# A change to a kernel

A Trainium2 kernel in Tile for eight cores. Each change is traced through the code before it is run; then its result is given, and at the end why.

## The inputs

From the reference program:

~~~python
D_MODEL = 2048
BATCH = 1
SEQ = 256
DEPTH = 1
POOL_WIDTH = D_MODEL // 2
POOL_WINDOWS = (2, 4, 8, 16)
POOL_GROUP = POOL_WIDTH // len(POOL_WINDOWS)
LRU_WIDTH = D_MODEL // 2
LRU_HEADS = 8
LRU_HEAD_DIM = LRU_WIDTH // LRU_HEADS
CONV_WIDTH = 4
LRU_C = 8.0
MIX_WIDTH = POOL_WIDTH + LRU_WIDTH
IN_PROJ_WIDTH = POOL_WIDTH + 2 * LRU_WIDTH
PEER_HEADS = 8
PEER_N_KEYS = 128
PEER_N_EXPERTS = PEER_N_KEYS * PEER_N_KEYS
PEER_D_KEY = 256
PEER_HALF = PEER_D_KEY // 2
PEER_TOPK = 16
PEER_CHUNK = 128
EPS = 1e-6
CHUNK = 64
Q_BLOCK = 128
SB_HEADS = 8
SB_HEAD_DIM = 128
D_SB = SB_HEADS * SB_HEAD_DIM
D_CONV = D_MODEL // 2
CONV_WIDTH_2 = 31
D_FF = 4 * D_MODEL
IN_SPLITS = (D_SB, D_SB, D_SB, D_CONV, D_CONV, D_MODEL, D_MODEL)
D_IN = sum(IN_SPLITS)
_drawn_inputs = setup_float32
def setup_float32(seed=0):
    out = dict(first_inputs(seed))
    for name, value in second_inputs(seed + 1).items():
        if name != "x":
            out[name + "_2"] = value
    return out
def setup_float32(seed=0):
    import zlib
    import numpy as np
    out = dict(_drawn_inputs(seed))
    spreads = {}
    factors = {'pool_b': 3.428,
     'gate_a_b': 22.026,
     'gate_x_b': 21.4,
     'g_pre_mix_2': 3.081,
     'g_conv_ln_2': 46.533,
     'b_conv_ln_2': 44.447,
     'g_post_mix_2': 10.321,
     'g_pre_mlp_2': 32.573,
     'g_post_mlp_2': 62.31,
     'b_in_2': 4.02,
     'b_dw_2': 5.443}
    for name, (base, spread) in spreads.items():
        noise = np.random.default_rng([zlib.crc32(name.encode()), seed]).standard_normal(out[name].shape)
        drawn = base * np.exp(spread * noise) if base else spread * noise
        out[name] = __import__('jax').numpy.asarray(drawn.astype(out[name].dtype))
    for name, factor in factors.items():
        out[name] = (out[name] * factor).astype(out[name].dtype)
    return out
def setup_inputs():
    return {k: jnp.asarray(v).astype(jnp.bfloat16) for k, v in setup_float32(0).items()}
~~~

## The kernel

This version passes the check below.

~~~python
import numpy as np
import ml_dtypes
from concourse import mybir
import concourse.bass as bass
from concourse.kernels.custom_comms import mesh
AX = ("core_a", "core_b", "hbm")
PAIR = ("core_a", "core_b")
RG = [list(range(8))]
ACT = mybir.ActivationFunctionType
ALU = mybir.AluOpType
BF = mybir.dt.bfloat16
F32 = mybir.dt.float32
HF = mybir.dt.float16
U32 = mybir.dt.uint32
D = 2048
S = 256
EPS = 1e-6
def input_shard_spec():
    return {
        "pool_w": (None, PAIR, None, "hbm"),
        "pool_b": (None, PAIR, "hbm"),
        "pool_scale": (None, AX),
        "conv_w": (None, None, AX),
        "conv_b": (None, AX),
        "gate_a_w": (None, AX, None, None),
        "gate_a_b": (None, AX, None),
        "gate_x_w": (None, AX, None, None),
        "gate_x_b": (None, AX, None),
        "lru_lambda": (None, AX),
        "peer_wq": (None, None, AX),
        "peer_keys1": (None, AX, None, None),
        "peer_keys2": (None, AX, None, None),
        "peer_u": (None, AX, None),
        "peer_v": (None, AX, None),
        "w_dw_2": (None, None, AX),
        "b_dw_2": (None, AX),
        "g_conv_ln_2": (None, AX),
        "b_conv_ln_2": (None, AX),
        "w_sb_out_2": (None, None, AX),
        "w_conv_out_2": (None, None, AX),
        "w_o_2": (None, AX, None),
        "w_up_2": (None, None, AX),
        "w_down_2": (None, AX, None),
    }
def _const_pack():
    p = np.arange(128)[:, None]
    f = np.arange(128)[None, :]
    ident = (p == f).astype(np.float32)
    iota = np.broadcast_to(f, (128, 128)).astype(np.float32)
    lt = (p < f).astype(np.float32)
    gt = (p > f).astype(np.float32)
    return np.concatenate([ident, iota, lt, gt], axis=1).astype(ml_dtypes.bfloat16)
def _pool_pack():
    out = np.zeros((8, 256, 256), np.float32)
    s0 = np.arange(256)[:, None]
    s1 = np.arange(256)[None, :]
    for c in range(8):
        w = 2 << (c // 2)
        m = ((s1 - s0) >= 0) & ((s1 - s0) < w)
        out[c] = m / np.minimum(s1 + 1, w) - (s0 == s1)
    return out.astype(np.float16)
def kernel(tc, ins, outs):
    nc = tc.nc
    out = outs[0]
    cpack = nc.inline_tensor(_const_pack(), name="cpack")
    ppack = nc.inline_tensor(_pool_pack(), name="ppack")
    pid = nc.sync.partition_id()
    def bc(ap, dim, n):
        a = ap.unsqueeze(dim)
        shp = list(a.shape)
        shp[dim] = n
        return a.to_broadcast(shp)
    from contextlib import ExitStack
    with ExitStack() as ctx:
        wp = ctx.enter_context(tc.tile_pool(name="wp", bufs=1))
        kp = ctx.enter_context(tc.tile_pool(name="kp", bufs=1))
        xp = ctx.enter_context(tc.tile_pool(name="xp", bufs=2))
        psp = ctx.enter_context(tc.tile_pool(name="psp", bufs=4, space=bass.MemoryType.PSUM))
        pst = ctx.enter_context(tc.tile_pool(name="pst", bufs=3, space=bass.MemoryType.PSUM))
        pss = ctx.enter_context(tc.tile_pool(name="pss", bufs=1, space=bass.MemoryType.PSUM))
        def wu(shape, dt=BF):
            return wp.tile(shape, dt, name="wu", tag="wu", bufs=17)
        def wv2(shape, dt=BF):
            return wp.tile(shape, dt, name="wv", tag="wv", bufs=16)
        def wx(shape, dt=BF):
            return wp.tile(shape, dt, name="wx", tag="wx", bufs=4)
        def b8(shape, dt=BF):
            return kp.tile(shape, dt, name="b8", tag="b8", bufs=6)
        class Arena:
            def __init__(self):
                self.t, self.o = None, 2048
            def __call__(self, shape, dt=F32):
                n = int(np.prod(shape[1:]))
                w = n if dt == F32 else (n + 1) // 2
                if self.o + w > 2048:
                    self.t, self.o = b8([128, 2048], F32), 0
                v = self.t[0:shape[0], self.o:self.o + w]
                self.o += w
                if dt != F32:
                    v = v.bitcast(dt)
                if len(shape) == 3:
                    v = v.rearrange("p (a b) -> p a b", a=shape[1])
                return v
        def kt(shape, dt=BF, name="k"):
            return kp.tile(shape, dt, name=name)
        def mm_ps(shape=(128, 512), dt=F32):
            return psp.tile(list(shape), dt, name="mm", tag="mm")
        def tr_ps(shape, dt=BF):
            return pst.tile(list(shape), dt, name="tr", tag="tr")
        def sm_ps(shape, dt=F32):
            return pss.tile(list(shape), dt, name="sm", tag="sm")
        NOSYNC = mybir.DependencyInfo(mybir.DependencyClass.NoSync, mybir.DependencyReason.DATA)
        SYNC = mybir.DependencyInfo(mybir.DependencyClass.Sync, mybir.DependencyReason.DATA)
        last = {}
        def pin(i):
            e = str(i.ins.engine)
            if e in last:
                tc.add_manual_dep(i.ins, last[e], NOSYNC, reason="order")
            last[e] = i.ins.name
            return i
        def mmul(*a, **k):
            return pin(nc.tensor.matmul(*a, **k))
        def tpose(*a, **k):
            return pin(nc.tensor.transpose(*a, **k))
        def act(*a, **k):
            return pin(nc.scalar.activation(*a, **k))
        def acopy(*a, **k):
            return pin(nc.scalar.copy(*a, **k))
        def table(name):
            pin(nc.scalar.preload_act_table_set(name))
        NLE, EXPT, GELU = "natural_log_exp_and_others", "exp_and_others", "gelu_apprx_tanh_and_others"
        flip = [0]
        def evac(o, i):
            flip[0] ^= 1
            if flip[0]:
                nc.vector.tensor_copy(o, i)
            else:
                acopy(o, i)
        wq_hist = []
        wlim = [1 << 30]
        gate = [None]
        def wdma(o, i):
            ins_ = pin(nc.sync.dma_start(out=o, in_=i))
            n = int(np.prod(o.shape[1:])) * 2
            tot = 0
            for prev, pn in reversed(wq_hist):
                if tot + pn > wlim[0]:
                    tc.add_manual_dep(ins_.ins, prev.ins.name, SYNC, reason="throttle")
                    break
                tot += pn
            if gate[0] is not None:
                tc.add_manual_dep(ins_.ins, gate[0], SYNC, reason="gate")
            wq_hist.append((ins_, n))
            return ins_
        xn = [wx([128, D]) for t in range(2)]
        for t in range(2):
            nc.sync.dma_start(out=xn[t][:], in_=ins["x"][0, t * 128:(t + 1) * 128, :])
        stG = kt([16, 128], name="stG")
        nc.scalar.dma_start(out=stG[:], in_=ins["norm1_g"].rearrange("l (k p) -> (l k) p", p=128))
        table(NLE)
        cst = kt([128, 512], name="cst")
        nc.scalar.dma_start(out=cst[:], in_=cpack[:, :])
        ident = cst[:, 0:128]
        iota = cst[:, 128:256]
        mlt = cst[:, 256:384]
        identh = kt([128, 128], HF, name="identh")
        nc.vector.tensor_copy(identh[:], ident)
        onesb = kt([128, 128], name="onesb")
        nc.vector.memset(onesb[:], 1.0)
        epst = kt([128, 1], F32, name="epst")
        nc.vector.memset(epst[:], EPS)
        stA = kt([22, 128], name="stA")
        row = 0
        def ld(src, n):
            nonlocal row
            nc.gpsimd.dma_start(out=stA[row:row + n, :], in_=src)
            r = row
            row += n
            return r
        r_cw = ld(ins["conv_w"].rearrange("l k p -> (l k) p"), 4)
        r_cb = ld(ins["conv_b"][:, :], 1)
        r_ga = ld(ins["gate_a_b"].rearrange("l g p -> (l g) p"), 1)
        r_gx = ld(ins["gate_x_b"].rearrange("l g p -> (l g) p"), 1)
        r_lm = ld(ins["lru_lambda"][:, :], 1)
        r_pb = ld(ins["pool_b"].rearrange("l g p -> (l g) p"), 1)
        r_psc = ld(ins["pool_scale"][:, :], 1)
        r_bdw = ld(ins["b_dw_2"][:, :], 1)
        r_gln = ld(ins["g_conv_ln_2"][:, :], 1)
        r_bln = ld(ins["b_conv_ln_2"][:, :], 1)
        r_bin = row
        gpid = nc.gpsimd.partition_id()
        ld(ins["b_in_2"][:, 0:5120].rearrange("l (j n) -> (l j) n", n=1024)[:, bass.ds(gpid * 128, 128)], 5)
        for j in range(2):
            ld(ins["b_in_2"][:, bass.ds(gpid * 256 + 5120 + 2048 * j, 256)].rearrange("l (k p) -> (l k) p", p=128), 2)
        gaw = kt([128, 2, 128], name="gaw")
        nc.gpsimd.dma_start(out=gaw[:, 0, :], in_=ins["gate_a_w"][0, 0, :, :])
        nc.gpsimd.dma_start(out=gaw[:, 1, :], in_=ins["gate_x_w"][0, 0, :, :])
        pA = kt([128, 2, 256], HF, name="pA")
        nc.gpsimd.dma_start(out=pA[:], in_=ppack.rearrange("c (t p) s -> p (c t) s", p=128)[:, bass.ds(gpid * 2, 2), :])
        plw = kt([128, 2, 128], name="plw")
        nc.gpsimd.dma_start(out=plw[:], in_=ins["pool_w"].rearrange("l g (t p) j -> p (l g t) j", p=128))
        xo = wx([32, D])
        nc.gpsimd.dma_start(out=xo[:], in_=ins["x"].rearrange("b s d -> (b s) d")[bass.ds(gpid * 32, 32), :])
        stB = kt([127, 128], name="stB")
        for j, nm in enumerate(["norm2_g", "norm_f_g", "g_pre_mix_2", "g_post_mix_2", "g_pre_mlp_2", "g_post_mlp_2"]):
            src = ins[nm]
            src = src.rearrange("(k p) -> k p", p=128) if len(src.shape) == 1 else src.rearrange("l (k p) -> (l k) p", p=128)
            nc.gpsimd.dma_start(out=stB[16 * j:16 * j + 16, :], in_=src)
        nc.gpsimd.dma_start(out=stB[96:127, :], in_=ins["w_dw_2"].rearrange("l k p -> (l k) p"))
        kk = kt([128, 2, 128], name="kk")
        nc.gpsimd.dma_start(out=kk[:, 0, :], in_=ins["peer_keys1"][0, 0, :, :])
        nc.gpsimd.dma_start(out=kk[:, 1, :], in_=ins["peer_keys2"][0, 0, :, :])
        win = [wu([128, 4, 512]) for _ in range(4)]
        wv = ins["w_in"].rearrange("l (k p) n -> p (l k) n", p=128)
        poff = nc.sync.snap((pid // 2) * 256)
        for g in range(4):
            ks = slice(4 * g, 4 * g + 4)
            wdma(win[g][:, :, 256:384], wv[:, ks, bass.ds(pid * 128 + 1024, 128)])
        for g in range(4):
            ks = slice(4 * g, 4 * g + 4)
            wdma(win[g][:, :, 384:512], wv[:, ks, bass.ds(pid * 128 + 2048, 128)])
        for g in range(4):
            ks = slice(4 * g, 4 * g + 4)
            wdma(win[g][:, :, 0:256], wv[:, ks, bass.ds(poff, 256)])
        class Quarters:
            def __init__(self, view, nk):
                self.view, self.nk, self.t = view, nk, {}
            def load(self, c):
                for i in range(self.nk // 2):
                    w = wv2([128, 2, 512])
                    wdma(w[:], self.view[:, 2 * i:2 * i + 2, 512 * c:512 * c + 512])
                    self.t[c, i] = w
            def tile(self, k, d):
                return self.t[d // 4, k // 2][:, k % 2, (d % 4) * 128:(d % 4 + 1) * 128]
        wov = ins["w_out"].rearrange("l (h k p) n -> p (l h) k n", h=2, p=128)
        wout = []
        for c in range(4):
            w = wv2([128, 2, 512])
            wdma(w[:], wov[:, :, bass.ds(pid, 1), 512 * c:512 * c + 512].rearrange("p h k n -> p (h k) n"))
            wout.append(w)
        wlim[0] = 6144
        uraw = []
        for i in range(16):
            if i == 6:
                wqv = ins["peer_wq"].rearrange("l (k p) n -> p (l k) n", p=128)
                wqs = []
                for g in range(2):
                    w = wx([128, 8, 256])
                    wdma(w[:], wqv[:, 8 * g:8 * g + 8, :])
                    wqs.append(w)
            pr = []
            for h in range(2):
                w = wv2([128, 1024])
                wdma(w[:], ins["peer_u"][0, i * 128:(i + 1) * 128, h * 1024:(h + 1) * 1024])
                pr.append(w)
            uraw.append(pr)
        def dcol(pair, d):
            return pair[d // 8][:, (d % 8) * 128:(d % 8 + 1) * 128]
        ones_f = kt([128, 128], F32, name="ones_f")
        nc.vector.memset(ones_f[:], 1.0)
        ones_c = kt([8, 128], F32, name="ones_c")
        nc.vector.memset(ones_c[:], 1.0 / 1024)
        iota8 = kt([128, 128, 8], name="iota8")
        nc.gpsimd.tensor_copy(iota8[:], bc(iota, 2, 8))
        ltri_f = kt([128, 128], F32, name="ltri_f")
        nc.vector.tensor_copy(ltri_f[:], cst[:, 384:512])
        def small_t(st_, n, name):
            pv = kt([128, n], F32, name=name)
            ps = tr_ps([128, n])
            tpose(ps[:], st_[:], ident[0:n, 0:n])
            nc.vector.tensor_copy(pv[:], ps[:])
            return pv
        pvG = small_t(stG, 16, "pvG")
        zT = b8([128, 16, S], HF)
        rss = []
        for t in range(2):
            junk = b8([128, D])
            ssq = xp.tile([128, 1], F32, name="ssq")
            act(junk[:], xn[t][:], ACT.Square, accum_out=ssq[:])
            ms = xp.tile([128, 1], F32, name="ms0")
            act(ms[:], ssq[:], ACT.Ln, bias=epst[:], scale=1.0 / D)
            rs = xp.tile([128, 1], F32, name="rs0")
            act(rs[:], ms[:], ACT.Exp, scale=-0.5)
            rss.append(rs)
        for t in range(2):
            zn = b8([128, D], HF)
            nc.vector.tensor_scalar(zn[:], xn[t][:], rss[t][:], None, ALU.mult)
            tk = slice(t * 128, (t + 1) * 128)
            for g in range(2):
                ps = tr_ps([128, 8, 128], HF)
                for k in range(8):
                    c = 8 * g + k
                    tpose(ps[:, k, :], zn[:, c * 128:(c + 1) * 128], identh[:])
                n = 4 if g else 8
                nc.vector.tensor_tensor(zT[:, 8 * g:8 * g + n, tk], ps[:, 0:n, :], bc(pvG[:, 8 * g:8 * g + n], 2, 128), ALU.mult)
                for k in range(n, 8):
                    act(zT[:, 8 * g + k, tk], ps[:, k, :], ACT.Copy, scale=pvG[:, 8 * g + k:8 * g + k + 1])
        uT = []
        def load_uT(n):
            for _ in range(n):
                i = len(uT)
                w = wu([128, 16, 128])
                for g in range(2):
                    ps = tr_ps([128, 8, 128])
                    for k in range(8):
                        tpose(ps[:, k, :], dcol(uraw[i], 8 * g + k), ident)
                    (acopy if uT_act[0] else evac)(w[:, 8 * g:8 * g + 8, :], ps[:])
                uT.append(w)
        uT_act = [False]
        ar = Arena()
        xlp = ar([128, S + 4])
        nc.vector.memset(xlp[:, 0:3], 0.0)
        ps_x = mm_ps([128, S])
        for k in range(16):
            mmul(ps_x[:], win[k // 4][:, k % 4, 256:384], zT[:, k, :], start=(k == 0), stop=(k == 15))
        acopy(xlp[:, 3:S + 3], ps_x[:])
        pvA = small_t(stA, 22, "pvA")
        def pa(r):
            return pvA[:, r:r + 1]
        lam = pa(r_lm)
        sc = kt([128, 8], F32, name="sc")
        act(sc[:, 0:1], lam, ACT.Abs)
        act(sc[:, 1:2], sc[:, 0:1], ACT.Exp, scale=-1.0)
        act(sc[:, 2:3], sc[:, 1:2], ACT.Ln, bias=1.0)
        table(EXPT)
        nc.vector.tensor_scalar(sc[:, 3:4], lam, 0.0, None, ALU.min)
        nc.vector.tensor_tensor(sc[:, 4:5], sc[:, 3:4], sc[:, 2:3], ALU.subtract)
        nc.vector.tensor_scalar(sc[:, 5:6], sc[:, 4:5], 8.0, None, ALU.mult)
        c8 = sc[:, 5:6]
        nc8 = kt([128, 1], F32, name="nc8")
        nc.vector.tensor_scalar(nc8[:], c8, -1.0, None, ALU.mult)
        hb = kt([128, 2], F32, name="hb")
        nc.vector.tensor_scalar(hb[:], pvA[:, r_ga:r_ga + 2], 0.5, None, ALU.mult)
        xc = ar([128, S])
        nc.vector.tensor_scalar(xc[:], xlp[:, 0:S], pa(r_cw), pa(r_cb), ALU.mult, ALU.add)
        for j in range(1, 4):
            nc.vector.scalar_tensor_tensor(xc[:], xlp[:, j:j + S], pa(r_cw + j), xc[:], ALU.mult, ALU.add)
        xcb = ar([128, S], HF)
        nc.vector.tensor_copy(xcb[:], xc[:])
        ps_g = mm_ps([128, S])
        for k in range(16):
            mmul(ps_g[:], win[k // 4][:, k % 4, 384:512], zT[:, k, :], start=(k == 0), stop=(k == 15))
        gl = ar([128, S])
        acopy(gl[:], ps_g[:])
        g2 = ar([128, S])
        act(g2[:], ps_g[:], ACT.Square)
        nc.vector.tensor_scalar(g2[:], g2[:], 0.044715, 1.0, ALU.mult, ALU.add)
        nc.vector.tensor_tensor(g2[:], g2[:], gl[:], ALU.mult)
        uN = ar([128, 2, 256], HF)
        def pool_proj(t):
            ps = mm_ps([128, 256])
            for k in range(16):
                mmul(ps[:], zT[:, k, t * 128:(t + 1) * 128], win[k // 4][:, k % 4, 0:256], start=(k == 0), stop=(k == 15))
            return ps
        ps0 = pool_proj(0)
        gt_ = []
        for h in range(2):
            ps = mm_ps([128, S])
            mmul(ps[:], gaw[:, h, :], xcb[:], start=True, stop=True)
            th = ar([128, S])
            act(th[:], ps[:], ACT.Tanh, bias=hb[:, h:h + 1], scale=0.5)
            nc.vector.tensor_scalar(th[:], th[:], 0.5, 0.5, ALU.mult, ALU.add)
            gt_.append(th)
        nc.vector.tensor_copy(uN[:, 0, :], ps0[:])
        act(g2[:], g2[:], ACT.Tanh, scale=0.7978845608028654)
        nc.vector.scalar_tensor_tensor(g2[:], g2[:], 1.0, gl[:], ALU.add, ALU.mult)
        av = ar([128, S])
        act(av[:], gt_[0][:], ACT.Exp, scale=c8)
        tv = ar([128, S])
        act(tv[:], gt_[0][:], ACT.Tanh, scale=nc8[:])
        table(NLE)
        a2 = ar([128, S])
        nc.vector.tensor_tensor(a2[:], av[:], av[:], ALU.mult)
        nc.vector.scalar_tensor_tensor(a2[:], a2[:], 1.0, tv[:], ALU.add, ALU.mult)
        nc.vector.tensor_scalar(a2[:], a2[:], 1e-18, None, ALU.max)
        ps1 = pool_proj(1)
        nc.vector.tensor_copy(uN[:, 1, :], ps1[:])
        act(a2[:], a2[:], ACT.Ln)
        act(a2[:], a2[:], ACT.Exp, scale=0.5)
        bv = ar([128, S])
        nc.vector.tensor_tensor(bv[:], gt_[1][:], xc[:], ALU.mult)
        nc.vector.tensor_tensor(bv[:], bv[:], a2[:], ALU.mult)
        hv = ar([128, S])
        nc.vector.tensor_tensor_scan(hv[:], av[:], bv[:], 0.0, ALU.mult, ALU.add)
        yT = ar([128, 2, S], HF)
        nc.vector.scalar_tensor_tensor(yT[:, 1, :], hv[:], 0.5, g2[:], ALU.mult, ALU.mult)
        dT = ar([128, 2, S], HF)
        for c in range(2):
            ps = mm_ps([128, S])
            for t in range(2):
                mmul(ps[:], uN[:, t, c * 128:(c + 1) * 128], pA[:, t, :], start=(t == 0), stop=(t == 1))
            acopy(dT[:, c, :], ps[:])
        load_uT(2)
        ps = mm_ps([128, S])
        for c in range(2):
            mmul(ps[:], plw[:, c, :], dT[:, c, :], start=(c == 0), stop=(c == 1))
        nc.vector.tensor_scalar(yT[:, 0, :], ps[:], pa(r_pb), pa(r_psc), ALU.add, ALU.mult)
        CH = ((0, 6), (6, 12), (12, 16))
        def partial_rs(lhs, rhs, nk, dt_, idm, post, between=None):
            pt = b8([128, 4096], dt_)
            rv = b8([128, 4096], dt_)
            def part(t, c):
                return t[:, 256 * CH[c][0]:256 * CH[c][1]].rearrange("p (s f) -> p s f", s=8)
            def finish(c):
                d0, d1 = CH[c]
                if between is not None:
                    between(c)
                acc = mm_ps([128, 32 * (d1 - d0)])
                for r in range(8):
                    mmul(acc[:], idm, part(rv, c)[:, r, :], start=(r == 0), stop=(r == 7))
                flush()
                post(c, acc[:].rearrange("p (k t) -> p k t", t=32))
            last_c = len(CH) - 1
            with tc.collective(replica_groups=RG, shared_outs=[rv[:]], sems=len(CH)) as cc:
                for c, (d0, d1) in enumerate(CH):
                    for d in range(d0, d1, 2):
                        ps = mm_ps([128, 2, 256])
                        for j in range(2):
                            for k in range(nk):
                                mmul(ps[:, j, :], lhs(k, d + j), rhs(k), start=(k == 0), stop=(k == nk - 1))
                        for j in range(2):
                            o = (d - d0 + j) * 32
                            evac(part(pt, c)[:, :, o:o + 32], ps[:, j, :].rearrange("p (s t) -> p s t", s=8))
                    inc = cc.remote_dma_broadcast_einops(part(rv, c), part(pt, c), remote_sem=cc.sems[c], rearrange="R p S f -> S p R f")
                    cc.wait_inc(cc.sems[c], inc, acquire=[part(rv, c)])
                    if nk > 2 and 1 <= c:
                        finish(c - 1)
                gate[0] = cc.last_trigger.ins.name
            for c in range(last_c if nk > 2 else 0, last_c + 1):
                finish(c)
            flush()
        todo = []
        def flush():
            for f in todo:
                f()
            todo.clear()
        pvB = xT = kT = None
        def late_params():
            nonlocal pvB, xT, kT
            pvB = small_t(stB, 127, "pvB")
            xT = kt([128, 16, 32], name="xT")
            ps = tr_ps([128, 16, 32])
            for k in range(16):
                tpose(ps[:, k, :], xo[:, k * 128:(k + 1) * 128], ident[0:32, 0:32])
            acopy(xT[:], ps[:])
            kT = kt([128, 2, 128], F32, name="kT")
            ps = tr_ps([128, 2, 128])
            for h in range(2):
                tpose(ps[:, h, :], kk[:, h, :], ident)
            acopy(kT[:], ps[:])
        def n512(name, dt=F32, bufs=1):
            return xp.tile([128, 16, 32], dt, name=name, tag=name, bufs=bufs)
        def n32(name):
            return xp.tile([128, 32], F32, name=name, tag=name)
        class Stats:
            def __init__(self, n):
                self.ps = [(sm_ps if j == 0 else mm_ps)([128, 32])[:] for j in range(n)]
            def sq(self, j, c, src):
                act(self.put(j, c, src.shape[1]), src, ACT.Square)
            def put(self, j, c, n):
                q = xp.tile([128, 6, 32], BF, name="sq", tag="sq", bufs=8)
                def run():
                    for k in range(n):
                        mmul(self.ps[j], onesb[:], q[:, k, :], start=(c == 0 and k == 0), stop=(c == -1 and k == n - 1))
                todo.append(run)
                return q[:, 0:n, :]
        def rsqrt(src, name):
            l = n32("lnr")
            act(l[:], src, ACT.Ln, bias=epst[:], scale=1.0 / D)
            r = n32(name)
            act(r[:], l[:], ACT.Exp, scale=-0.5)
            return r
        def hc(t, c):
            return t[:, 8 * c:8 * c + 8, :]
        def cc_(t, c):
            return t[:, CH[c][0]:CH[c][1], :]
        def st_c(c):
            return -1 if c == len(CH) - 1 else c
        def mul_bc(o, a, r):
            nc.vector.tensor_tensor(o, a, bc(r[:], 1, 8), ALU.mult)
        def gvec(j, c):
            return bc(pvB[:, 16 * j + CH[c][0]:16 * j + CH[c][1]], 2, 32)
        def gather(fill):
            al = b8([128, 2, 8, 8, 32], HF)
            zp = kp.tile([128, 2, 8, 32], HF, name="zpre", tag="zpre")
            with tc.collective(replica_groups=RG, shared_outs=[al[:]], sems=2) as cc:
                for c in range(2):
                    fill(c, zp[:, c])
                    inc = cc.remote_dma_broadcast_einops(
                        al[:, c].rearrange("p r k t -> p r (k t)"), zp[:, c].rearrange("p k t -> p (k t)"),
                        remote_sem=cc.sems[c], repeat="R p f -> S p R f")
                    cc.wait_inc(cc.sems[c], inc, acquire=[al[:, c]])
                gate[0] = cc.last_trigger.ins.name
            return lambda k: al[:, k // 8, :, k % 8, :]
        def v3(ap):
            return ap.rearrange("p (r t) -> p r t", r=8)
        def mm16(outs_, lhs, z):
            for hh in range(2):
                for o, l in zip(outs_, lhs):
                    for k in range(8 * hh, 8 * hh + 8):
                        mmul(v3(o), l(k), z(k), start=(k == 0), stop=(k == 15))
        h1 = kt([128, 16, 32], F32, name="h1")
        hg = n512("hg")
        st = Stats(1)
        def post1(c, acc):
            nc.vector.tensor_tensor(cc_(h1, c), cc_(xT, c), acc, ALU.add)
            st.sq(0, st_c(c), cc_(h1, c))
            nc.vector.tensor_tensor(cc_(hg, c), cc_(h1, c), gvec(0, c), ALU.mult)
        partial_rs(lambda k, d: wout[d // 4][:, k, (d % 4) * 128:(d % 4 + 1) * 128], lambda k: yT[:, k, :], 2, HF, identh[:], post1,
                   lambda c: late_params() if c == 0 else load_uT(1))
        rs = rsqrt(st.ps[0], "ra")
        table(GELU)
        z2a = gather(lambda c, o: mul_bc(o, hc(hg, c), rs))
        load_uT(3)
        uT_act[0] = True
        wlim[0] = 8192
        vwl = Quarters(ins["peer_v"][0].rearrange("(k p) n -> p k n", p=128), 16)
        vwl.load(0)
        vwl.load(1)
        aSt = b8([128, 16, S])
        nU = [0]
        def expert_act(n):
            for _ in range(n):
                i = nU[0]
                ps = mm_ps([128, S])
                mm16([ps[:]], [lambda k: uT[i][:, k, :]], z2a)
                act(aSt[:, i, :], ps[:], ACT.Gelu_apprx_tanh)
                nU[0] += 1
                if len(uT) < 16:
                    load_uT(1)
        qT = kt([128, 2, S], F32, name="qT")
        ps_q = [mm_ps([128, S]) for _ in range(2)]
        mm16([p[:] for p in ps_q], [lambda k, h=h: wqs[k // 8][:, k % 8, h * 128:(h + 1) * 128] for h in range(2)], z2a)
        acopy(qT[:, 0, :], ps_q[0][:])
        nc.vector.tensor_copy(qT[:, 1, :], ps_q[1][:])
        ss = []
        for t in range(2):
            ps = mm_ps([128, 2, 128])
            for h in range(2):
                mmul(ps[:, h, :], qT[:, h, t * 128:(t + 1) * 128], kT[:, h, :], start=True, stop=True)
            s = xp.tile([128, 2, 128], F32, name="s")
            acopy(s[:], ps[:])
            ss.append(s)
        Ls = sm_ps([16, 3, S], BF)
        iota16 = iota[:, 0:16]
        for t in range(2):
            s = ss[t]
            V = xp.tile([128, 2, 16], F32, name="V")
            I = xp.tile([128, 2, 16], U32, name="I")
            s2 = xp.tile([128, 2, 128], F32, name="s2", bufs=1)
            for h in range(2):
                nc.vector.max(V[:, h, 0:8], s[:, h, :])
                nc.vector.max_index(I[:, h, 0:8], V[:, h, 0:8], s[:, h, :])
                nc.vector.match_replace(s2[:, h, :], V[:, h, 0:8], s[:, h, :], -3.0e38)
                nc.vector.max(V[:, h, 8:16], s2[:, h, :])
                nc.vector.max_index(I[:, h, 8:16], V[:, h, 8:16], s2[:, h, :])
            If = xp.tile([128, 2, 16], BF, name="If")
            nc.vector.tensor_copy(If[:], I[:])
            cand = xp.tile([128, 16, 16], F32, name="cand")
            nc.vector.tensor_tensor(cand[:], bc(V[:, 0, :], 2, 16), bc(V[:, 1, :], 1, 16), ALU.add)
            cf = cand[:].rearrange("p a b -> p (a b)")
            T = xp.tile([128, 16], F32, name="T")
            P = xp.tile([128, 16], U32, name="P")
            c2 = xp.tile([128, 256], F32, name="c2", bufs=1)
            nc.vector.max(T[:, 0:8], cf)
            nc.vector.max_index(P[:, 0:8], T[:, 0:8], cf)
            nc.vector.match_replace(c2[:], T[:, 0:8], cf, -3.0e38)
            nc.vector.max(T[:, 8:16], c2[:])
            nc.vector.max_index(P[:, 8:16], T[:, 8:16], c2[:])
            expert_act(1 if t else 2)
            dd = xp.tile([128, 16], F32, name="dd")
            nc.vector.tensor_scalar(dd[:], T[:], T[:, 0:1], None, ALU.subtract)
            ee = xp.tile([128, 16], F32, name="ee")
            act(dd[:], dd[:], ACT.Tanh, scale=0.5)
            ab = xp.tile([128, 2, 16], U32, name="ab")
            nc.vector.tensor_scalar(ab[:, 0, :], P[:], 4, None, ALU.logical_shift_right)
            nc.vector.tensor_scalar(ab[:, 1, :], P[:], 15, None, ALU.bitwise_and)
            abf = xp.tile([128, 2, 16], BF, name="abf")
            nc.vector.tensor_copy(abf[:], ab[:])
            L = xp.tile([128, 3, 16], BF, name="L")
            for h in range(2):
                eq = xp.tile([128, 16, 16], BF, name="eq")
                nc.vector.tensor_tensor(eq[:], bc(abf[:, h, :], 2, 16), bc(iota16, 1, 16), ALU.is_equal)
                nc.vector.tensor_tensor(eq[:], eq[:], bc(If[:, h, :], 1, 16), ALU.mult)
                with nc.allow_low_precision("small integers"):
                    nc.vector.tensor_reduce(L[:, h, :], eq[:], mybir.AxisListType.X, ALU.add)
            nc.vector.tensor_scalar(ee[:], dd[:], -1.0, 1.0, ALU.mult, ALU.add)
            nc.vector.reciprocal(ee[:], ee[:])
            nc.vector.scalar_tensor_tensor(ee[:], dd[:], 1.0, ee[:], ALU.add, ALU.mult)
            se = xp.tile([128, 1], F32, name="se")
            nc.vector.tensor_reduce(se[:], ee[:], mybir.AxisListType.X, ALU.add)
            nc.vector.reciprocal(se[:], se[:])
            nc.vector.tensor_scalar(L[:, 2, :], ee[:], se[:], None, ALU.mult)
            expert_act(1)
            for c in range(3):
                tpose(Ls[:, c, t * 128:(t + 1) * 128], L[:, c, :], ident)
        Lp = kt([16, 8, 3, 32], name="Lp")
        for c in range(3):
            nc.vector.tensor_copy(Lp[:, :, c, :], Ls[:, c, :].rearrange("p (s t) -> p s t", s=8))
        Lr = kt([128, 3, 32], name="Lr")
        Gs = b8([128, 8, 16, 32])
        Gr = b8([128, 8, 16, 32])
        with tc.collective(replica_groups=RG, shared_outs=[Lr[:], Gr[:]], sems=2) as cc:
            inc = cc.remote_dma_broadcast_einops(
                Lr[:].rearrange("p c t -> p (c t)"), Lp[:].rearrange("p s c t -> p s (c t)"),
                remote_sem=cc.sems[0], rearrange="R k S f -> S (R k) f")
            cc.wait_inc(cc.sems[0], inc, acquire=[Lr[:]])
            expert_act(1)
            for b in range(4):
                tb = slice(8 * b, 8 * b + 8)
                oo = wx([128, 2, 128, 8])
                o1, o2 = oo[:, 0], oo[:, 1]
                nc.vector.tensor_tensor(o1, iota8[:], bc(Lr[:, 0, tb], 1, 128), ALU.is_equal)
                nc.vector.tensor_tensor(o1, o1, bc(Lr[:, 2, tb], 1, 128), ALU.mult)
                nc.vector.tensor_tensor(o2, iota8[:], bc(Lr[:, 1, tb], 1, 128), ALU.is_equal)
                expert_act(1)
                for g in range(2):
                    ps = tr_ps([128, 4, 128], F32)
                    for j in range(4):
                        mmul(ps[:, j, :], o2[:, :, 4 * g + j], o1[:, :, 4 * g + j], start=True, stop=True)
                    t0 = 8 * b + 4 * g
                    evac(Gs[:].rearrange("p s i t -> p (s i) t")[:, :, t0:t0 + 4], ps[:].rearrange("p t i -> p i t"))
            inc = cc.remote_dma_broadcast_einops(
                Gr[:].rearrange("p r i t -> p r (i t)"), Gs[:].rearrange("p s i t -> p s (i t)"),
                remote_sem=cc.sems[1], rearrange="R p S f -> S p R f")
            cc.wait_inc(cc.sems[1], inc, acquire=[Gr[:]])
        expert_act(16 - nU[0])
        w2 = []
        w2v = ins["w_in_2"].rearrange("l (k p) n -> p (l k) n", p=128)
        for base in (3072, 4096, 0, 1024, 2048):
            w = wu([128, 16, 128])
            for g in range(4):
                wdma(w[:, 4 * g:4 * g + 4, :], w2v[:, 4 * g:4 * g + 4, bass.ds(pid * 128 + base, 128)])
            w2.append(w)
        w2g = []
        for base in (5120, 7168):
            for g in range(2):
                w = wu([128, 8, 256])
                wdma(w[:], w2v[:, 8 * g:8 * g + 8, bass.ds(pid * 256 + base, 256)])
                w2g.append(w)
        wso = []
        for nm in ("w_sb_out_2", "w_conv_out_2"):
            w = wu([128, 8, 256])
            wdma(w[:], ins[nm].rearrange("l (k p) n -> p (l k) n", p=128))
            wso.append(w)
        vwl.load(2)
        wo = []
        for h in range(2):
            w = wu([128, D])
            wdma(w[:], ins["w_o_2"][0, h * 128:(h + 1) * 128, :])
            wo.append(w)
        vwl.load(3)
        wup = []
        wuv = ins["w_up_2"].rearrange("l (k p) n -> p (l k) n", p=128)
        def load_wup(n):
            for g in range(len(wup), len(wup) + n):
                w = wu([128, 2, 1024])
                wdma(w[:], wuv[:, 2 * g:2 * g + 2, :])
                wup.append(w)
        load_wup(4)
        for i in range(16):
            nc.vector.tensor_tensor(v3(aSt[:, i, :]), v3(aSt[:, i, :]), Gr[:, :, i, :], ALU.mult)
        table(NLE)
        dgs = [wx([128, 16, 128]) for _ in range(2)]
        for j in range(31):
            nc.vector.tensor_scalar(dgs[j // 16][:, j % 16, :], ident, pvB[:, 96 + j:97 + j], None, ALU.mult)
        hf = n512("hf")
        hg2 = n512("hg")
        st2 = Stats(2)
        def post2(c, acc):
            nc.vector.tensor_tensor(cc_(h1, c), cc_(h1, c), acc, ALU.add)
            st2.sq(0, st_c(c), cc_(h1, c))
            nc.vector.tensor_tensor(cc_(hf, c), cc_(h1, c), gvec(1, c), ALU.mult)
            st2.sq(1, st_c(c), cc_(hf, c))
            nc.vector.tensor_tensor(cc_(hg2, c), cc_(hf, c), gvec(2, c), ALU.mult)
        partial_rs(vwl.tile, lambda k: aSt[:, k, :], 16, BF, ident, post2)
        l2 = n32("lnr")
        act(l2[:], st2.ps[0], ACT.Ln, bias=epst[:], scale=1.0 / D)
        rr = kt([128, 32], F32, name="rr")
        act(rr[:], l2[:], ACT.Exp, scale=-1.0)
        ra2 = n32("ra")
        act(ra2[:], l2[:], ACT.Exp, scale=-0.5)
        nc.vector.tensor_tensor(rr[:], rr[:], st2.ps[1], ALU.mult)
        rb = rsqrt(rr[:], "rb")
        nc.vector.tensor_tensor(rb[:], rb[:], ra2[:], ALU.mult)
        z3 = gather(lambda c, o: mul_bc(o, hc(hg2, c), rb))
        table(EXPT)
        x2 = kt([128, 16, 32], F32, name="x2")
        xg = h1
        for c in range(2):
            mul_bc(hc(x2, c), hc(hf, c), ra2)
            nc.vector.tensor_tensor(hc(xg, c), hc(x2, c), bc(pvB[:, 64 + 8 * c:72 + 8 * c], 2, 32), ALU.mult)
        load_wup(4)
        def w2l(j):
            return lambda k: w2[j][:, k, :]
        b_in = [pa(r_bin + 3), pa(r_bin + 4), pa(r_bin + 0), pa(r_bin + 1), pa(r_bin + 2)]
        hb2 = kt([128, 5], F32, name="hb2")
        nc.vector.tensor_scalar(hb2[:, 0:1], pa(r_bin + 4), 0.5, None, ALU.mult)
        nc.vector.tensor_scalar(hb2[:, 1:5], pvA[:, r_bin + 5:r_bin + 9], 0.5, None, ALU.mult)
        ar = Arena()
        up_ = ar([128, 32 + S], BF)
        nc.vector.memset(up_[:, 0:30], 0.0)
        ps_a, ps_b = mm_ps([128, S]), mm_ps([128, S])
        mm16([ps_a[:], ps_b[:]], [w2l(0), w2l(1)], z3)
        sg = xp.tile([128, S], F32, name="sg", bufs=1)
        act(sg[:], ps_b[:], ACT.Tanh, bias=hb2[:, 0:1], scale=0.5)
        table(NLE)
        nc.vector.tensor_scalar(sg[:], sg[:], 0.5, 0.5, ALU.mult, ALU.add)
        nc.vector.scalar_tensor_tensor(up_[:, 30:30 + S], ps_a[:], b_in[0], sg[:], ALU.add, ALU.mult)
        qkv = ar([128, 3, S], BF)
        def proj_qkv(j):
            ps = mm_ps([128, S])
            mm16([ps[:]], [w2l(2 + j)], z3)
            nc.vector.tensor_scalar(qkv[:, j, :], ps[:], b_in[2 + j], None, ALU.add)
        sgt = ar([128, 4, S])
        def proj_gate(j):
            ps = tr_ps([128, S], F32)
            mm16([ps[:]], [lambda k: w2g[2 * (j // 2) + k // 8][:, k % 8, (j % 2) * 128:(j % 2 + 1) * 128]], z3)
            return ps
        proj_qkv(0)
        psc = mm_ps([128, S])
        for j in range(31):
            mmul(psc[:], dgs[j // 16][:, j % 16, :], up_[:, j:j + S], start=(j == 0), stop=(j == 30))
        uc = ar([128, 2, S])
        nc.vector.tensor_scalar(uc[:, 0, :], psc[:], pa(r_bdw), None, ALU.add)
        act(uc[:, 1, :], psc[:], ACT.Square, bias=pa(r_bdw))
        proj_qkv(1)
        pst_ = mm_ps([128, 512])
        mmul(pst_[:], ones_f[:], uc[:].rearrange("p a s -> p (a s)"), start=True, stop=True)
        st1 = ar([1, 512])
        nc.vector.tensor_copy(st1[:], pst_[0:1, :])
        sta = kt([8, 512], F32, name="sta")
        oua = b8([128, 2, 8, S])
        with tc.collective(replica_groups=RG, shared_outs=[sta[:], oua[:]], sems=3) as cc:
            inc = cc.remote_dma_broadcast_einops(sta[:], st1[:], remote_sem=cc.sems[0], repeat="R p f -> S (R p) f")
            cc.wait_inc(cc.sems[0], inc, acquire=[sta[:]])
            scale = 1.0 / float(np.sqrt(128.0))
            psz = mm_ps([128, 384])
            mmul(psz[:, 0:256], qkv[:, 1, 0:128], qkv[:, 0, :], start=True, stop=True)
            mmul(psz[:, 256:384], qkv[:, 1, 128:256], qkv[:, 0, 128:256], start=True, stop=True)
            za = ar([128, 384])
            lz = ar([128, 384])
            l1 = ar([128, 384])
            ls = ar([128, 384])
            act(za[:], psz[:], ACT.Abs, scale=scale)
            act(lz[:], za[:], ACT.Exp, scale=-1.0)
            act(lz[:], lz[:], ACT.Ln, bias=1.0)
            nc.vector.tensor_scalar(l1[:], psz[:], -scale, 0.0, ALU.mult, ALU.min)
            nc.vector.tensor_tensor(l1[:], l1[:], lz[:], ALU.subtract)
            for o in (0, 256):
                nc.vector.tensor_tensor(l1[:, o:o + 128], l1[:, o:o + 128], mlt, ALU.mult)
            nc.vector.tensor_scalar(ls[:], psz[:], scale, 0.0, ALU.mult, ALU.min)
            nc.vector.tensor_tensor(ls[:], ls[:], lz[:], ALU.subtract)
            proj_qkv(2)
            psl = mm_ps([128, 512])
            mmul(psl[:], ones_c[:], sta[:], start=True, stop=True)
            psf = mm_ps([128, 384])
            mmul(psf[:, 0:128], ltri_f[:], l1[:, 0:128], start=True, stop=True)
            mmul(psf[:, 128:256], ltri_f[:], l1[:, 128:256], start=True, stop=False)
            mmul(psf[:, 128:256], ones_f[:], l1[:, 256:384], start=False, stop=True)
            mmul(psf[:, 256:384], ltri_f[:], l1[:, 256:384], start=True, stop=True)
            var = ar([128, S])
            act(var[:], psl[:, 0:S], ACT.Square)
            nc.vector.tensor_tensor(var[:], psl[:, S:], var[:], ALU.subtract)
            nc.vector.tensor_scalar(var[:], var[:], 0.0, EPS, ALU.max, ALU.add)
            act(var[:], var[:], ACT.Ln)
            act(var[:], var[:], ACT.Exp, scale=-0.5)
            mu = ar([128, S])
            nc.vector.tensor_tensor(mu[:], uc[:, 0, :], psl[:, 0:S], ALU.subtract)
            nc.vector.tensor_tensor(mu[:], mu[:], var[:], ALU.mult)
            nc.vector.tensor_scalar(mu[:], mu[:], pa(r_gln), pa(r_bln), ALU.mult, ALU.add)
            nc.vector.tensor_tensor(ls[:], ls[:], psf[:], ALU.add)
            aT = ar([128, 384], BF)
            act(aT[:], ls[:], ACT.Exp)
            for o in (0, 256):
                nc.vector.tensor_tensor(aT[:, o:o + 128], aT[:, o:o + 128], mlt, ALU.mult)
            nc.vector.tensor_scalar(var[:], mu[:], -44.0, None, ALU.max)
            act(var[:], var[:], ACT.Exp, scale=-1.0)
            act(var[:], var[:], ACT.Ln, bias=1.0)
            act(var[:], var[:], ACT.Exp, scale=-1.0)
            table(EXPT)
            uU = kt([128, S], name="uU")
            nc.vector.tensor_tensor(uU[:], mu[:], var[:], ALU.mult)
            pg0 = proj_gate(0)
            vN = ar([128, 2, 128], BF)
            ps = tr_ps([128, 2, 128])
            for t in range(2):
                tpose(ps[:, t, :], qkv[:, 2, t * 128:(t + 1) * 128], ident)
            nc.vector.tensor_copy(vN[:], ps[:])
            pso = mm_ps([128, S])
            mmul(pso[:, 0:128], vN[:, 0, :], aT[:, 0:128], start=True, stop=True)
            mmul(pso[:, 128:256], vN[:, 0, :], aT[:, 128:256], start=True, stop=False)
            mmul(pso[:, 128:256], vN[:, 1, :], aT[:, 256:384], start=False, stop=True)
            oT = kt([128, S], name="oT")
            nc.vector.tensor_copy(oT[:], pso[:])
            inc = cc.remote_dma_broadcast_einops(oua[:, 0], oT[:], remote_sem=cc.sems[1], repeat="R p f -> S p R f")
            cc.wait_inc(cc.sems[1], inc, acquire=[oua[:, 0]])
            inc = cc.remote_dma_broadcast_einops(oua[:, 1], uU[:], remote_sem=cc.sems[2], repeat="R p f -> S p R f")
            cc.wait_inc(cc.sems[2], inc, acquire=[oua[:, 1]])
        for j in range(4):
            pg = proj_gate(j) if j else pg0
            act(sgt[:, j, :], pg[:], ACT.Tanh, bias=hb2[:, 1 + j:2 + j], scale=0.5)
            nc.vector.tensor_scalar(sgt[:, j, :], sgt[:, j, :], 0.5, 0.5, ALU.mult, ALU.add)
        table(NLE)
        mT = ar([128, 2, S], BF)
        for a in range(2):
            for c in range(2):
                ps = mm_ps([128, S])
                for k in range(8):
                    mmul(ps[:], wso[a][:, k, c * 128:(c + 1) * 128], oua[:, a, k, :], start=(k == 0), stop=(k == 7))
                m = sgt[:, 2 * a + c, :]
                nc.vector.tensor_tensor(m, m, ps[:], ALU.mult)
        for c in range(2):
            nc.vector.tensor_tensor(mT[:, c, :], sgt[:, c, :], sgt[:, 2 + c, :], ALU.add)
        hf3 = n512("hf")
        hg3 = n512("hg")
        st3 = Stats(3)
        def post3(c, acc):
            st3.sq(0, st_c(c), acc)
            nc.vector.tensor_tensor(cc_(hf3, c), acc, gvec(3, c), ALU.mult)
            st3.sq(1, st_c(c), cc_(hf3, c))
            q = st3.put(2, st_c(c), CH[c][1] - CH[c][0])
            nc.vector.tensor_tensor(q, cc_(hf3, c), cc_(x2, c), ALU.mult)
            nc.vector.tensor_tensor(cc_(hg3, c), cc_(hf3, c), gvec(4, c), ALU.mult)
        partial_rs(lambda k, d: wo[k][:, d * 128:(d + 1) * 128], lambda k: mT[:, k, :], 2, BF, ident, post3)
        ra3 = rsqrt(st3.ps[0], "ra")
        s4 = n32("s4")
        nc.vector.tensor_tensor(s4[:], ra3[:], st3.ps[1], ALU.mult)
        nc.vector.scalar_tensor_tensor(s4[:], st3.ps[2], 2.0, s4[:], ALU.mult, ALU.add)
        nc.vector.tensor_tensor(s4[:], s4[:], ra3[:], ALU.mult)
        nc.vector.tensor_tensor(s4[:], s4[:], rr[:], ALU.add)
        nc.vector.tensor_scalar(s4[:], s4[:], 0.0, None, ALU.max)
        rb3 = rsqrt(s4[:], "rb")
        for c in range(2):
            mul_bc(hc(hg3, c), hc(hg3, c), ra3)
            nc.vector.tensor_tensor(hc(hg3, c), hc(hg3, c), hc(xg, c), ALU.add)
        z4 = gather(lambda c, o: mul_bc(o, hc(hg3, c), rb3))
        for c in range(2):
            mul_bc(hc(hf3, c), hc(hf3, c), ra3)
            nc.vector.tensor_tensor(hc(x2, c), hc(hf3, c), hc(x2, c), ALU.add)
        wdl = Quarters(ins["w_down_2"][0].rearrange("(k p) n -> p k n", p=128), 8)
        for c in range(4):
            wdl.load(c)
        fT = b8([128, 8, S])
        for f2 in range(0, 8, 2):
            pf = [mm_ps([128, S]) for _ in range(2)]
            mm16([p[:] for p in pf], [lambda k, f=f: wup[k // 2][:, k % 2, f * 128:(f + 1) * 128] for f in (f2, f2 + 1)], z4)
            for j in range(2):
                rl = xp.tile([128, S], F32, name="rl")
                act(rl[:], pf[j][:], ACT.Relu)
                nc.vector.tensor_tensor(fT[:, f2 + j, :], rl[:], pf[j][:], ALU.mult)
        hf4 = n512("hf")
        st4 = Stats(1)
        def post4(c, acc):
            st4.sq(0, st_c(c), acc)
            nc.vector.tensor_tensor(cc_(hf4, c), acc, gvec(5, c), ALU.mult)
        partial_rs(wdl.tile, lambda k: fT[:, k, :], 8, BF, ident, post4)
        ra4 = rsqrt(st4.ps[0], "ra")
        fa = b8([128, 2, 8, 256])
        fin = wx([128, 2, 256])
        ov = out.rearrange("b (r t) (c k f) -> c k t (b r) f", t=32, c=2, k=4)
        with tc.collective(replica_groups=RG, shared_outs=[fa[:]], sems=2) as cc:
            for c in range(2):
                mul_bc(hc(hf4, c), hc(hf4, c), ra4)
                xog = xp.tile([128, 2, 4, 32], BF, name="xog")
                nc.vector.tensor_tensor(xog[:].rearrange("p g k t -> p k g t"), hc(hf4, c).rearrange("p (k g) t -> p k g t", g=2),
                                        hc(x2, c).rearrange("p (k g) t -> p k g t", g=2), ALU.add)
                ps = tr_ps([128, 2, 128])
                for g in range(2):
                    tpose(ps[:, g, :], xog[:, g, :, :].rearrange("p k t -> p (k t)"), ident)
                nc.vector.tensor_copy(fin[:, c, :], ps[:].rearrange("p g d -> p (g d)"))
                inc = cc.remote_dma_broadcast_einops(fa[:, c], fin[:, c, :], remote_sem=cc.sems[c], repeat="R p f -> S p R f")
                cc.wait_inc(cc.sems[c], inc, acquire=[fa[:, c]])
        for c in range(2):
            for k in range(4):
                (nc.sync if k % 2 == 0 else nc.scalar).dma_start(out=ov[c, k], in_=fa[32 * k:32 * k + 32, c, :, :])
~~~

## The check

Each version is built for the chip and then run in the instruction-level simulator with its race detector on. The run must end, and the outputs must be finite and agree with the reference within bounds. A version can fail by a data race, a semaphore race, a deadlock, NaN or inf, wrong values, a read of memory that it has not written, or a refusal by the build. The simulator fills memory that was never written with NaN and refuses most reads of bytes that still belong to an earlier tile. Tile gives a tile its slot at its first write; tiles of one tag take their slots in the order in which the code first writes them, while other ready work may be reordered; a deadlock over slots is found when the kernel is built. The race detector takes semaphore waits and drains, with what follows from them, as order. Queue order serves between TensorE's matmuls and transposes, except in the row-tile case below; on another engine it does not order a compute instruction's write after an earlier compute instruction's read, whatever the distance. It also counts as data races, when nothing orders them, two engines on one PSUM bank and 32-partition quadrant, reads included; two matmuls from different row tiles of one tiling mode into one bank and quadrant; and two Pool instructions in which different Q7 cores both read or both write the same 16 partitions, the cores being counted from each operand's start partition. A wait on an engine's compute instruction covers its earlier compute instructions. Most reads of SBUF or PSUM bytes last written under another tensor's name are refused, padding included.

## Change 1, to the kernel above

~~~diff
--- before.py
+++ after.py
@@ -225,11 +225,13 @@
         class Quarters:
             def __init__(self, view, nk):
                 self.view, self.nk, self.t = view, nk, {}
+            def load1(self, c, i):
+                w = wv2([128, 2, 512])
+                wdma(w[:], self.view[:, 2 * i:2 * i + 2, 512 * c:512 * c + 512])
+                self.t[c, i] = w
             def load(self, c):
                 for i in range(self.nk // 2):
-                    w = wv2([128, 2, 512])
-                    wdma(w[:], self.view[:, 2 * i:2 * i + 2, 512 * c:512 * c + 512])
-                    self.t[c, i] = w
+                    self.load1(c, i)
             def tile(self, k, d):
                 return self.t[d // 4, k // 2][:, k % 2, (d % 4) * 128:(d % 4 + 1) * 128]
         wov = ins["w_out"].rearrange("l (h k p) n -> p (l h) k n", h=2, p=128)
@@ -296,10 +298,11 @@
                 for k in range(n, 8):
                     act(zT[:, 8 * g + k, tk], ps[:, k, :], ACT.Copy, scale=pvG[:, 8 * g + k:8 * g + k + 1])
         uT = []
+        uT_all = [wu([128, 16, 128]) for _ in range(16)]
         def load_uT(n):
             for _ in range(n):
                 i = len(uT)
-                w = wu([128, 16, 128])
+                w = uT_all[i]
                 for g in range(2):
                     ps = tr_ps([128, 8, 128])
                     for k in range(8):
@@ -515,8 +518,46 @@
         uT_act[0] = True
         wlim[0] = 8192
         vwl = Quarters(ins["peer_v"][0].rearrange("(k p) n -> p k n", p=128), 16)
-        vwl.load(0)
-        vwl.load(1)
+        w2v = ins["w_in_2"].rearrange("l (k p) n -> p (l k) n", p=128)
+        w2, w2g, wso, wo, wup = [], [], [], [], []
+        def load_w2():
+            i = len(w2) + len(w2g)
+            if i < 5:
+                w = wu([128, 16, 128])
+                for g in range(4):
+                    wdma(w[:, 4 * g:4 * g + 4, :], w2v[:, 4 * g:4 * g + 4, bass.ds(pid * 128 + (3072, 4096, 0, 1024, 2048)[i], 128)])
+                w2.append(w)
+            else:
+                g, base = (i - 5) % 2, (5120, 7168)[(i - 5) // 2]
+                w = wu([128, 8, 256])
+                wdma(w[:], w2v[:, 8 * g:8 * g + 8, bass.ds(pid * 256 + base, 256)])
+                w2g.append(w)
+        wuv = ins["w_up_2"].rearrange("l (k p) n -> p (l k) n", p=128)
+        def load_wup(n):
+            for g in range(len(wup), len(wup) + n):
+                w = wu([128, 2, 1024])
+                wdma(w[:], wuv[:, 2 * g:2 * g + 2, :])
+                wup.append(w)
+        def load_next(n):
+            for _ in range(n):
+                i = len(w2) + len(w2g) + len(wso) + len(wo) + len(wup)
+                if i < 9:
+                    load_w2()
+                elif i < 11:
+                    w = wu([128, 8, 256])
+                    wdma(w[:], ins[("w_sb_out_2", "w_conv_out_2")[i - 9]].rearrange("l (k p) n -> p (l k) n", p=128))
+                    wso.append(w)
+                elif i < 13:
+                    w = wu([128, D])
+                    wdma(w[:], ins["w_o_2"][0, (i - 11) * 128:(i - 10) * 128, :])
+                    wo.append(w)
+                else:
+                    load_wup(1)
+        vq = [(c, i) for c in range(4) for i in range(8)]
+        def load_v(n):
+            for _ in range(n):
+                vwl.load1(*vq.pop(0))
+        load_next(1)
         aSt = b8([128, 16, S])
         nU = [0]
         def expert_act(n):
@@ -528,6 +569,9 @@
                 nU[0] += 1
                 if len(uT) < 16:
                     load_uT(1)
+                if 1 <= i <= 8:
+                    load_v(2)
+                load_next(1)
         qT = kt([128, 2, S], F32, name="qT")
         ps_q = [mm_ps([128, S]) for _ in range(2)]
         mm16([p[:] for p in ps_q], [lambda k, h=h: wqs[k // 8][:, k % 8, h * 128:(h + 1) * 128] for h in range(2)], z2a)
@@ -625,39 +669,7 @@
                 remote_sem=cc.sems[1], rearrange="R p S f -> S p R f")
             cc.wait_inc(cc.sems[1], inc, acquire=[Gr[:]])
         expert_act(16 - nU[0])
-        w2 = []
-        w2v = ins["w_in_2"].rearrange("l (k p) n -> p (l k) n", p=128)
-        for base in (3072, 4096, 0, 1024, 2048):
-            w = wu([128, 16, 128])
-            for g in range(4):
-                wdma(w[:, 4 * g:4 * g + 4, :], w2v[:, 4 * g:4 * g + 4, bass.ds(pid * 128 + base, 128)])
-            w2.append(w)
-        w2g = []
-        for base in (5120, 7168):
-            for g in range(2):
-                w = wu([128, 8, 256])
-                wdma(w[:], w2v[:, 8 * g:8 * g + 8, bass.ds(pid * 256 + base, 256)])
-                w2g.append(w)
-        wso = []
-        for nm in ("w_sb_out_2", "w_conv_out_2"):
-            w = wu([128, 8, 256])
-            wdma(w[:], ins[nm].rearrange("l (k p) n -> p (l k) n", p=128))
-            wso.append(w)
-        vwl.load(2)
-        wo = []
-        for h in range(2):
-            w = wu([128, D])
-            wdma(w[:], ins["w_o_2"][0, h * 128:(h + 1) * 128, :])
-            wo.append(w)
-        vwl.load(3)
-        wup = []
-        wuv = ins["w_up_2"].rearrange("l (k p) n -> p (l k) n", p=128)
-        def load_wup(n):
-            for g in range(len(wup), len(wup) + n):
-                w = wu([128, 2, 1024])
-                wdma(w[:], wuv[:, 2 * g:2 * g + 2, :])
-                wup.append(w)
-        load_wup(4)
+        load_v(16)
         for i in range(16):
             nc.vector.tensor_tensor(v3(aSt[:, i, :]), v3(aSt[:, i, :]), Gr[:, :, i, :], ALU.mult)
         table(NLE)
~~~

### Trace

1. Hunks in order.
 - `Quarters.load1` splits out the body of `load`; tag `wv` (16 slots of 2 KiB).
 - `uT_all` makes the sixteen `uT` tile objects early; tag `wu` (17 slots of 4 KiB). `load_uT` takes `uT_all[i]`.
 - `vwl.load(0)` and `load(1)` are removed; `load_w2`, `load_wup`, `load_next`, `load_v` are defined, and `load_next(1)` is called once.
 - `expert_act` gains `load_v(2)` for `1 <= i <= 8` and `load_next(1)` for every i.
 - The later load block goes; `load_v(16)` stands in its place.

2. Helpers. `load` with nk=16 calls `load1(c, 0..7)`, the same tiles as before; `wdl` with nk=8 calls 0..3. The keys `t[c, i]` match `tile`. `vq` pops (0,0)..(3,7), 32 entries: 8 x 2 in `expert_act` plus 16 at the end make 32.

3. Indices in `load_next`. One call comes first, then one per expert, 17 in all, i = 0..16. Indices 0..4 give the bases 3072, 4096, 0, 1024, 2048. Indices 5..8 give (g, base) = (0,5120), (1,5120), (0,7168), (1,7168), the order that `w2g[2 * (j // 2) + k // 8]` expects. Then come two `wso`, two `wo`, and 13..16 are four `wup`. The later `load_wup(4)` continues from `len(wup)` = 4 to 8. All names used later are defined.

4. Do the `uT_all` objects hold slots early? A slot comes with the first write, so sixteen early calls take nothing. The writing order on `wu` is win 0..3, uT0..6, w2[0], then per expert one uT (experts 0 to 8 only) and one next load. Before `load_next(1)` the uT count is 2 + 2 (`between` at c = 1, 2) + 3 = 7.

5. Live `wu` tiles, with win read out. After expert i ≤ 8, uT written is 8+i and uT read is i+1, so 7 are live; next tiles written are i+2.
 - i = 0: 7+2 = 9.
 - i = 4: 7+6 = 13.
 - i = 8: 7+10 = 17, the limit.
 - i = 9: 6+11 = 17.
 - i = 15: 0+17 = 17.
 The uT written inside expert 8 comes before that expert's load, at 7+9 = 16. Each expert reads its own uT in `mm16` before the new tile is written, so every allocation can be met from releases earlier in the code. Slots come from a pool of free ones, so `w2[0]` outliving a younger uT does not block it.

6. Live `wv` tiles. Written: 4 `wout`, 32 `uraw`, then V. After expert 1's `load_uT(1)`, uT0..8 are built, `uraw` 9..15 remain (14 tiles), and two V tiles make 16. Expert 4: uT0..11 built, 8 uraw plus 8 V = 16. Expert 8: none plus 16 = 16. An exact fit. Expert 0 has no `load_v`, as needed: uT7 built leaves 16 uraw tiles.

7. Is there a cycle through the sync pins? `w2[0]`'s DMAs are pinned behind the last `uraw` DMA. That is the 36th `wv` tile and needs 20 releases: four `wout` and uraw pairs 0..7. But only uT0..6 precede `w2[0]` in the code; uT7 comes in expert 0, and its first write must follow `w2[0]`'s in tag order. This looks like w2[0] → uraw15 → uraw7 released → uT7 → w2[0].

8. The link to test is uraw7 → uT7. Pair 7 is read by `tpose(ps[:, k, :], dcol(uraw[i], 8 * g + k), ident)` into a `tr` tile; the write into uT7 is the later copy. The two groups need two `tr` tiles and the tag has three. The transposes follow on TensorE the `qT` products, the score products and expert 0's `mm16`, none of which reads a next tile; the gelu and the earlier copies do not either. So pair 7 is freed by transposes alone, the last `uraw` DMA goes out, `w2[0]` follows, and then the copies into uT7. The loop is open at that point.

9. Later experts. uT8's first write follows `w2[1]`, which is pinned only behind `w2[0]` and takes a slot that is free by step 5. V0 is pinned behind `w2[1]` and needs uraw8, read by expert 1's transposes before it. From here all needs point backwards in code.

10. `load_v(16)`. V16..31 need V0..15 released, which are read in the second `partial_rs`: c=0 quarters after d = 3, c=1 after d = 7. Those products need only V0..15. The removed block had the same dependence with `wo` and `wup` queued behind it; now these come ahead of it. d = 8 reads quarter 2, whose loads need only quarter 0's release. The later `load_wup(4)` and the `wdl` loads queue behind V31, and V31 depends on nothing after d = 7.

11. Throttle and gate. `wdma` searches `wq_hist` backwards, so its dependencies point to earlier DMAs. `gate[0]` is the z2a gather's trigger until the second `partial_rs`; the `Lr`/`Gr` collective does not set it. Both directions are backwards.

12. Loads now stand inside the `Lr`/`Gr` collective. Their targets are `wu` and `wv` tiles, not `Lr`, `Gr`, `Lp` or `Gs`. Expert 7's products stand behind `Lr`-dependent ones on TensorE, so some loads wait for peers' `Lr`, but the `Lr` send stands earlier in code. What the collective itself forbids is not printed.

13. Data safety. A slot's reuse by a DMA after TensorE reads goes through Tile's release, which depends on all accessors. The Trainium skill's DMA page says only the full semaphore count means landed data; Tile places those waits, and these tiles have separate written regions. Every new tile is written in full before its read: `w2` in four groups of four k, the others whole. Sizes are 4 KiB for `wu` and 2 KiB for `wv`, with no growth of either tag.

14. Values: the same sources go to the same consumers, with the products unchanged. No new compute operand appears.

15. Weighing. The riskiest new access is the first write of `w2[0]` before uT7, with exact fits of 17 and 16 slots. It closes on the transposes, which release `uraw[7]` into `tr` tiles without needing uT7's slot. The remaining doubt is a slot deadlock in the builder. The forecast is a pass.

Verdict before the run: it passes the check (chance of passing: 77 in 100).

### Result

The version passed the check.

## Why change 1 passed

A near version deadlocked:

~~~text
concourse.bass_interp.DeadlockException: Deadlock detected!
Tile tr_1039 (needed by I-1040, InstMatmult from kernel.py::124) is waiting for a slot of tag 'tr' (without tag= or offset=, a tile's tag is its name) of pool 'pst' (bufs=3); all of that tag's slots are held by tr_1000, tr_1029, tr_990.
Tile wv_786 (needed by I-787, InstDMACopy from kernel.py::143) is waiting for a slot of tag 'wv' (without tag= or offset=, a tile's tag is its name) of pool 'wp' (bufs=16); all of that tag's slots are held by wv_227, wv_229, wv_231, wv_233, wv_235, wv_237, wv_239, wv_241, wv_243, wv_245, wv_247, wv_249, wv_251, wv_253, wv_255, wv_784.
[cut]
~~~

From that version to this one (the hunks that bear on the fault; 2 others are left out):

~~~diff
--- before.py
+++ after.py
@@ -538,26 +539,24 @@
                 wdma(w[:], wuv[:, 2 * g:2 * g + 2, :])
                 wup.append(w)
-        vq = [(c, i) for c in range(2) for i in range(8)]
-        for c, i in vq[:4]:
-            vwl.load1(c, i)
-        load_w2()
-        wlim[0] = 6144
-        for j in range(6):
-            for c, i in vq[4 + 2 * j:6 + 2 * j]:
-                vwl.load1(c, i)
-            load_w2()
-        load_w2()
-        load_w2()
-        for nm in ("w_sb_out_2", "w_conv_out_2"):
-            w = wu([128, 8, 256])
-            wdma(w[:], ins[nm].rearrange("l (k p) n -> p (l k) n", p=128))
-            wso.append(w)
-        for h in range(2):
-            w = wu([128, D])
-            wdma(w[:], ins["w_o_2"][0, h * 128:(h + 1) * 128, :])
-            wo.append(w)
-        load_wup(4)
-        vwl.load(2)
-        vwl.load(3)
+        def load_next(n):
+            for _ in range(n):
+                i = len(w2) + len(w2g) + len(wso) + len(wo) + len(wup)
+                if i < 9:
+                    load_w2()
+                elif i < 11:
+                    w = wu([128, 8, 256])
+                    wdma(w[:], ins[("w_sb_out_2", "w_conv_out_2")[i - 9]].rearrange("l (k p) n -> p (l k) n", p=128))
+                    wso.append(w)
+                elif i < 13:
+                    w = wu([128, D])
+                    wdma(w[:], ins["w_o_2"][0, (i - 11) * 128:(i - 10) * 128, :])
+                    wo.append(w)
+                else:
+                    load_wup(1)
+        vq = [(c, i) for c in range(4) for i in range(8)]
+        def load_v(n):
+            for _ in range(n):
+                vwl.load1(*vq.pop(0))
+        load_next(1)
         aSt = b8([128, 16, S])
         nU = [0]
@@ -571,4 +570,7 @@
                 if len(uT) < 16:
                     load_uT(1)
+                if 1 <= i <= 8:
+                    load_v(2)
+                load_next(1)
         qT = kt([128, 2, S], F32, name="qT")
         ps_q = [mm_ps([128, S]) for _ in range(2)]
~~~

The riskiest place is the `wu` queue around uT7. Seven uT tiles precede the first next load. With `load_next(1)` once before the experts and once per expert, uT7's copies wait only for `w2[0]`. That load is pinned behind the last `uraw` DMA, which needs pair 7 released. The transposes alone release it, using two of the three `tr` tiles. Pacing then fits exactly: 17 `wu` tiles after expert 8, and 14 `uraw` plus two V tiles after expert 1, making 16 `wv`.

The near version wrote 9 + 2 + 2 + 4 = 17 next tiles between uT6 and uT7, with V0..3 pinned ahead of them and V4..15 between them. The 17 alone would fill `wu`, and none is read before uT7.

Its message fits. The fifteen oldest `wv` holders, `wv_227` to `wv_255`, are likely `uraw`, and `wv_784` is likely V0. `wv_786` likely needs the second half of pair 8. `tr_1039` likely is that half's transpose, blocked because likely uT7's two groups and uT8's first group hold all three `tr` slots. Their copies wait for the 17 loads, which are pinned behind `wv_786`.

The deciding rule is the stated check rule: first writes within one tag follow code order. The pin comes from the code.

On a chip. No chip run of this version is shown, and a pass in the simulator leaves that open.

The trace in hindsight. Steps 7 and 8 decided it: pair 7 goes free by transposes into two of three `tr` tiles, before uT7's slot is needed. Steps 5 and 6 recount correctly: 7 + 10 = 17, 6 + 11 = 17, and 14 + 2, 8 + 8 and 0 + 16 all make 16. Step 7's 36 − 16 = 20 releases also holds. The result settles step 15's doubt about a slot deadlock, and step 12's doubt about loads inside the collective as far as this check goes; the collective's own rules, as that step says, are not printed. Separately, `wait_inc` by default holds no engine, and the loads touch no acquired buffer.

To carry over. When prefetch loads move ahead of tiles of the same tag still to be written, count the tag's live tiles trip by trip, and follow each pinned load to the reads that free its slot, checking that those reads do not need a tile queued behind it.
